# Attention in the mixer: softmax normalisation moved from the probability transposes to the output of the value products, with the two spare PSUM banks reassigned and the schedules of all four engines shifted

A Trainium2 kernel in raw Bass, reviewed for correctness before it was run.

## The reference

~~~python
import jax, jax.numpy as jnp
from jax import lax
import numpy as np
D_MODEL = 1024
BATCH = 1
SEQ = 512
DEPTH = 2
CTX_LEN = 256
GRID_W = 64
HEAD_DIM = 64
A_HEADS = 6
A_KV_HEADS = 2
B_HEADS = 6
B_KV_HEADS = 2
C_GROUPS = 4
C_GROUP_DIM = 64
A_Q = A_HEADS * HEAD_DIM
A_KV = A_KV_HEADS * HEAD_DIM
B_Q = B_HEADS * HEAD_DIM
B_KV = B_KV_HEADS * HEAD_DIM
C_WIDTH = C_GROUPS * C_GROUP_DIM
MIX_WIDTH = A_Q + B_Q + C_WIDTH
D_IN = A_Q + 2 * A_KV + B_Q + 2 * B_KV + C_WIDTH
WINDOW = 128
BLOCK = 128
D_FF = 2816
ROPE_THETA = 10000.0
NORM_EPS = 1e-6
N_MOD = 9
NEG_INF = -1e30
kernel_name = "hybrid_window_axial_fourier_macaron_dit"
def rms_norm(x, g):
    xf = x.astype(jnp.float32)
    y = xf * lax.rsqrt(jnp.mean(xf * xf, axis=-1, keepdims=True) + NORM_EPS)
    return (y * g.astype(jnp.float32)).astype(x.dtype)
def modulate(x, shift, scale):
    return x * (1 + scale) + shift
def swiglu(x, w_gate, w_up, w_down):
    return (jax.nn.silu(x @ w_gate) * (x @ w_up)) @ w_down
def axial_rope_angles(length):
    t = jnp.arange(length)
    row = (t // GRID_W).astype(jnp.float32)
    col = (t % GRID_W).astype(jnp.float32)
    half = HEAD_DIM // 2
    inv = ROPE_THETA ** (-jnp.arange(0, half, 2, dtype=jnp.float32) / half)
    return row[:, None] * inv, col[:, None] * inv
def _rotate_half(x, ang):
    n2 = x.shape[-1] // 2
    cos = jnp.cos(ang)[:, None, :]
    sin = jnp.sin(ang)[:, None, :]
    x1, x2 = x[..., :n2], x[..., n2:]
    return jnp.concatenate([x1 * cos - x2 * sin, x2 * cos + x1 * sin], axis=-1)
def apply_axial_rope(x, ang_row, ang_col):
    xf = x.astype(jnp.float32)
    half = HEAD_DIM // 2
    out = jnp.concatenate([_rotate_half(xf[..., :half], ang_row),
                           _rotate_half(xf[..., half:], ang_col)], axis=-1)
    return out.astype(x.dtype)
def split_mixer_inputs(u):
    bn, length = u.shape[:2]
    sizes = (A_Q, A_KV, A_KV, B_Q, B_KV, B_KV, C_WIDTH)
    idx = [int(i) for i in np.cumsum(sizes)[:-1]]
    qa, ka, va, qb, kb, vb, uf = jnp.split(u, idx, axis=-1)
    heads = lambda t: t.reshape(bn, length, -1, HEAD_DIM)
    return heads(qa), heads(ka), heads(va), heads(qb), heads(kb), heads(vb), uf
def window_attention_latent(q, k, v, k_ctx, v_ctx, sink):
    bn, length = q.shape[:2]
    nb = length // BLOCK
    g = A_HEADS // A_KV_HEADS
    span = BLOCK + 2 * WINDOW
    scale = HEAD_DIM ** -0.5
    qb = q.reshape(bn, nb, BLOCK, A_KV_HEADS, g, HEAD_DIM)
    pad = ((0, 0), (WINDOW, WINDOW), (0, 0), (0, 0))
    kp, vp = jnp.pad(k, pad), jnp.pad(v, pad)
    def band(t):
        return jnp.concatenate(
            [t[:, s:s + length].reshape(bn, nb, BLOCK, A_KV_HEADS, HEAD_DIM) for s in (0, BLOCK, 2 * BLOCK)],
            axis=2)
    kb, vb = band(kp), band(vp)
    s_band = jnp.einsum('bnqkgd,bnskd->bnkgqs', qb, kb, preferred_element_type=jnp.float32) * scale
    s_ctx = jnp.einsum('bnqkgd,bskd->bnkgqs', qb, k_ctx, preferred_element_type=jnp.float32) * scale
    qpos = jnp.arange(nb)[:, None, None] * BLOCK + jnp.arange(BLOCK)[None, :, None]
    kpos = jnp.arange(nb)[:, None, None] * BLOCK - WINDOW + jnp.arange(span)[None, None, :]
    valid = (jnp.abs(kpos - qpos) <= WINDOW) & (kpos >= 0) & (kpos < length)
    s_band = jnp.where(valid[None, :, None, None], s_band, NEG_INF)
    sink_l = jnp.broadcast_to(sink.astype(jnp.float32).reshape(1, 1, A_KV_HEADS, g, 1, 1),
                              s_band.shape[:-1] + (1,))
    p = jax.nn.softmax(jnp.concatenate([s_band, s_ctx, sink_l], axis=-1), axis=-1)
    lc = k_ctx.shape[1]
    p_band = p[..., :span].astype(v.dtype)
    p_ctx = p[..., span:span + lc].astype(v.dtype)
    o = (jnp.einsum('bnkgqs,bnskd->bnqkgd', p_band, vb)
         + jnp.einsum('bnkgqs,bskd->bnqkgd', p_ctx, v_ctx))
    return o.reshape(bn, length, A_Q)
def global_attention_latent(q, k, v, k_ctx, v_ctx):
    bn, length = q.shape[:2]
    nb = length // BLOCK
    g = B_HEADS // B_KV_HEADS
    scale = HEAD_DIM ** -0.5
    qb = q.reshape(bn, nb, BLOCK, B_KV_HEADS, g, HEAD_DIM).transpose(1, 0, 2, 3, 4, 5)
    def one_block(qblk):
        s_lat = jnp.einsum('bqkgd,bskd->bkgqs', qblk, k, preferred_element_type=jnp.float32) * scale
        s_ctx = jnp.einsum('bqkgd,bskd->bkgqs', qblk, k_ctx, preferred_element_type=jnp.float32) * scale
        p = jax.nn.softmax(jnp.concatenate([s_lat, s_ctx], axis=-1), axis=-1).astype(v.dtype)
        return (jnp.einsum('bkgqs,bskd->bqkgd', p[..., :length], v)
                + jnp.einsum('bkgqs,bskd->bqkgd', p[..., length:], v_ctx))
    o = lax.map(one_block, qb)
    return o.transpose(1, 0, 2, 3, 4, 5).reshape(bn, length, B_Q)
def ctx_attention(q, k, v, sink=None):
    bn, lc, hq, _ = q.shape
    hk = k.shape[2]
    g = hq // hk
    qg = q.reshape(bn, lc, hk, g, HEAD_DIM)
    s = jnp.einsum('bqkgd,bskd->bkgqs', qg, k, preferred_element_type=jnp.float32) * (HEAD_DIM ** -0.5)
    if sink is not None:
        sink_l = jnp.broadcast_to(sink.astype(jnp.float32).reshape(1, hk, g, 1, 1), s.shape[:-1] + (1,))
        s = jnp.concatenate([s, sink_l], axis=-1)
    p = jax.nn.softmax(s, axis=-1)[..., :lc].astype(v.dtype)
    o = jnp.einsum('bkgqs,bskd->bqkgd', p, v)
    return o.reshape(bn, lc, hq * HEAD_DIM)
def fourier_mix(u, w_four):
    bn, length = u.shape[:2]
    ug = u.astype(jnp.float32).reshape(bn, length, C_GROUPS, C_GROUP_DIM)
    f = jnp.fft.fft2(ug, axes=(1, 3), norm='ortho').real.astype(u.dtype)
    return jnp.einsum('blgc,gcd->blgd', f, w_four).reshape(bn, length, C_WIDTH)
def trunk_layer(h, hc, c, c_ctx, p, ang_row, ang_col, update_ctx):
    mod = (jax.nn.silu(c) @ p['w_ada'] + p['b_ada'])[:, None, :]
    mod_c = jax.nn.silu(c_ctx) @ p['w_ada'] + p['b_ada']
    s1, sc1, g1, s2, sc2, g2, s3, sc3, g3 = jnp.split(mod, N_MOD, axis=-1)
    s1c, sc1c, g1c, s2c, sc2c, g2c, s3c, sc3c, g3c = jnp.split(mod_c, N_MOD, axis=-1)
    h = h + 0.5 * g1 * swiglu(modulate(rms_norm(h, p['g_ffn1']), s1, sc1), p['w1_gate'], p['w1_up'], p['w1_down'])
    hc = hc + 0.5 * g1c * swiglu(modulate(rms_norm(hc, p['g_ffn1']), s1c, sc1c), p['w1_gate'], p['w1_up'], p['w1_down'])
    qa, ka, va, qb, kb, vb, uf = split_mixer_inputs(modulate(rms_norm(h, p['g_mix']), s2, sc2) @ p['w_in'])
    qa_c, ka_c, va_c, qb_c, kb_c, vb_c, uf_c = split_mixer_inputs(
        modulate(rms_norm(hc, p['g_mix']), s2c, sc2c) @ p['w_in'])
    qb, kb = rms_norm(qb, p['g_qn']), rms_norm(kb, p['g_kn'])
    qb_c, kb_c = rms_norm(qb_c, p['g_qn']), rms_norm(kb_c, p['g_kn'])
    qa, ka = apply_axial_rope(qa, ang_row, ang_col), apply_axial_rope(ka, ang_row, ang_col)
    qb, kb = apply_axial_rope(qb, ang_row, ang_col), apply_axial_rope(kb, ang_row, ang_col)
    o = jnp.concatenate([
        window_attention_latent(qa, ka, va, ka_c, va_c, p['sink']),
        global_attention_latent(qb, kb, vb, kb_c, vb_c),
        fourier_mix(uf, p['w_four']),
    ], axis=-1) @ p['w_out']
    h = h + g2 * o
    h = h + 0.5 * g3 * swiglu(modulate(rms_norm(h, p['g_ffn2']), s3, sc3), p['w2_gate'], p['w2_up'], p['w2_down'])
    if update_ctx:
        oc = jnp.concatenate([
            ctx_attention(qa_c, ka_c, va_c, p['sink']),
            ctx_attention(qb_c, kb_c, vb_c),
            fourier_mix(uf_c, p['w_four']),
        ], axis=-1) @ p['w_out']
        hc = hc + g2c * oc
        hc = hc + 0.5 * g3c * swiglu(modulate(rms_norm(hc, p['g_ffn2']), s3c, sc3c),
                                     p['w2_gate'], p['w2_up'], p['w2_down'])
    return h, hc
def setup_inputs(seed: int = 0) -> dict:
    key = jax.random.key(seed)
    ks = jax.random.split(key, 24)
    f32 = jnp.float32
    nrm = lambda k, shape, s: jax.random.normal(k, shape, f32) * s
    gain = lambda k, shape: 1.0 + 0.02 * jax.random.normal(k, shape, f32)
    D, L = DEPTH, D_MODEL
    return {
        'x': nrm(ks[0], (BATCH, SEQ, D_MODEL), 1.0),
        'c': nrm(ks[1], (BATCH, D_MODEL), 1.0),
        'ctx': nrm(ks[2], (BATCH, CTX_LEN, D_MODEL), 1.0),
        'c_ctx': nrm(ks[3], (D_MODEL,), 1.0),
        'w_ada': nrm(ks[4], (D, L, N_MOD * L), 0.5 * L ** -0.5),
        'b_ada': nrm(ks[5], (D, N_MOD * L), 0.01),
        'g_ffn1': gain(ks[6], (D, L)),
        'g_mix': gain(ks[7], (D, L)),
        'g_ffn2': gain(ks[8], (D, L)),
        'w_in': nrm(ks[9], (D, L, D_IN), L ** -0.5),
        'g_qn': gain(ks[10], (D, HEAD_DIM)),
        'g_kn': gain(ks[11], (D, HEAD_DIM)),
        'sink': nrm(ks[12], (D, A_HEADS), 0.5),
        'w_four': nrm(ks[13], (D, C_GROUPS, C_GROUP_DIM, C_GROUP_DIM), C_GROUP_DIM ** -0.5),
        'w_out': nrm(ks[14], (D, MIX_WIDTH, L), MIX_WIDTH ** -0.5),
        'w1_gate': nrm(ks[15], (D, L, D_FF), L ** -0.5),
        'w1_up': nrm(ks[16], (D, L, D_FF), L ** -0.5),
        'w1_down': nrm(ks[17], (D, D_FF, L), D_FF ** -0.5),
        'w2_gate': nrm(ks[18], (D, L, D_FF), L ** -0.5),
        'w2_up': nrm(ks[19], (D, L, D_FF), L ** -0.5),
        'w2_down': nrm(ks[20], (D, D_FF, L), D_FF ** -0.5),
        'g_final': gain(ks[21], (L,)),
    }
def reference(x, c, ctx, c_ctx, w_ada, b_ada, g_ffn1, g_mix, g_ffn2, w_in, g_qn, g_kn, sink, w_four,
              w_out, w1_gate, w1_up, w1_down, w2_gate, w2_up, w2_down, g_final):
    length = x.shape[1]
    ang_row, ang_col = axial_rope_angles(length)
    h, hc = x, ctx
    for l in range(DEPTH):
        p = {
            'w_ada': w_ada[l], 'b_ada': b_ada[l], 'g_ffn1': g_ffn1[l], 'g_mix': g_mix[l], 'g_ffn2': g_ffn2[l],
            'w_in': w_in[l], 'g_qn': g_qn[l], 'g_kn': g_kn[l], 'sink': sink[l], 'w_four': w_four[l],
            'w_out': w_out[l], 'w1_gate': w1_gate[l], 'w1_up': w1_up[l], 'w1_down': w1_down[l],
            'w2_gate': w2_gate[l], 'w2_up': w2_up[l], 'w2_down': w2_down[l],
        }
        h, hc = trunk_layer(h, hc, c, c_ctx, p, ang_row, ang_col, update_ctx=(l < DEPTH - 1))
    return rms_norm(h, g_final)
_drawn_inputs = setup_inputs
def setup_inputs(seed=0):
    import zlib
    import numpy as np
    out = dict(_drawn_inputs(seed))
    spreads = {}
    factors = {'ctx': 2.857,
     'b_ada': 5.073,
     'g_ffn1': 8.0,
     'g_mix': 8.0,
     'g_ffn2': 8.0,
     'g_qn': 8.0,
     'g_kn': 8.0,
     'sink': 8.0,
     'g_final': 2.748}
    for name, (base, spread) in spreads.items():
        noise = np.random.default_rng([zlib.crc32(name.encode()), seed]).standard_normal(out[name].shape)
        drawn = base * np.exp(spread * noise) if base else spread * noise
        out[name] = __import__('jax').numpy.asarray(drawn.astype(out[name].dtype))
    for name, factor in factors.items():
        out[name] = (out[name] * factor).astype(out[name].dtype)
    return out
~~~

## The kernel before

This version passed the check below.

Parts that the change does not touch are left out, as marked.

~~~python
from contextlib import ExitStack
import numpy as np
import concourse.bass as bass
from concourse import mybir
F32 = mybir.dt.float32
F32R = mybir.dt.float32r
BF16 = mybir.dt.bfloat16
ALU = mybir.AluOpType
ACT = mybir.ActivationFunctionType
AX = mybir.AxisListType
P = 128
D_MODEL, SEQ, CTX, DEPTH, D_FF = 1024, 512, 256, 2, 2816
GRID_W, HD, N_MOD = 64, 64, 9
NORM_EPS, NEG_INF, ROPE_THETA = 1e-6, -1e30, 10000.0
TOK = SEQ + CTX
KD = D_MODEL // P
NF = D_FF // P
GROUPS = 2
GF = NF // GROUPS
W_IN_TILES, W_OUT_TILES = 12, 8
FFN_TILES = 2 * NF + GROUPS * KD
SCALE = float(HD) ** -0.5
ADA_COLS = 384
ADA_UNITS = N_MOD * D_MODEL // ADA_COLS
UNITS_PER_STAGE = ADA_UNITS // 3
FIRST_UNITS = 6
UC = ADA_COLS // P
MODC = N_MOD * KD
KB, QB, KA, QA, VA, VB, UF = 0, (1, 2, 3), 4, (5, 6, 7), 8, 9, (10, 11)
ROPED = 8
P_RING, LAG = 3, 2
# ... lines 32 to 84 left out
def build(nc, x_t, ctx_t, c_cols, w_ada, b_ada, gains, g_final, qk_gain, sink, w_in, w_four, w_out,
# ... lines 86 to 89 left out
    with ctx:
        sem_of = {}
        def sem(name):
            sem_of[name] = ctx.enter_context(nc.semaphore(name))
# ... lines 94 to 172 left out
        scratch = nc.dram_tensor("qk_parts", [8, 2, P, TOK], F32).ap()
        ring = [ctx.enter_context(nc.psum_tensor(f"ring{i}", [P, 1024], F32)) for i in range(2)]
        side = ctx.enter_context(nc.psum_tensor("side", [P, 1024], F32))
        bank = [ctx.enter_context(nc.psum_tensor(f"bank{i}", [P, 512], F32)) for i in range(2)]
# ... lines 177 to 190 left out
        std_done, inv_done, vec_ready = sem("std_done"), sem("inv_done"), sem("vec_ready")
        rdiag_lat, rdiag_ctx = sem("rdiag_lat"), sem("rdiag_ctx")
        rstd_lat, rstd_ctx = sem("rstd_lat"), sem("rstd_ctx")
        t1_ready, mod_done, x_ready = sem("t1_ready"), sem("mod_done"), sem("x_ready")
        pos_loaded = sem("pos_loaded")
        tab_loaded, wf_zeroed, wf_loaded = sem("tab_loaded"), sem("wf_zeroed"), sem("wf_loaded")
        evac_done, four_mm, four_ready = sem("evac_done"), sem("four_mm"), sem("four_ready")
        v_turned, vhi_done, v_ready = sem("v_turned"), sem("vhi_done"), sem("v_ready")
        f1_done, v1_even, v1_odd = sem("f1_done"), sem("v1_even"), sem("v1_odd")
        f2_done = sem("f2_done")
        bn_done, bstd_done, brstd_done, unorm_done = sem("bn_done"), sem("bstd_done"), sem("brstd_done"), sem("unorm_done")
        sqh_done, rot_done, rope_done, qhi_done, qlo_done = sem("sqh_done"), sem("rot_done"), sem("rope_done"), sem("qhi_done"), sem("qlo_done")
        stored = [sem("stored_even"), sem("stored_odd")]
        stack_loaded = [sem("stack_loaded_even"), sem("stack_loaded_odd")]
        sc_done, max_done, nm_ready, exp_done = sem("sc_done"), sem("max_done"), sem("nm_ready"), sem("exp_done")
        tot_done, inv_ready, diag_done = sem("tot_done"), sem("inv_ready"), sem("diag_done")
        sink_exp_done = sem("sink_exp_done")
        p_turned, pth_done, pt_ready, pv_done = sem("p_turned"), sem("pth_done"), sem("pt_ready"), sem("pv_done")
        corr_done, osum_done, ohi_done, olo_done = sem("corr_done"), sem("osum_done"), sem("ohi_done"), sem("olo_done")
        fhi_done, flo_done = sem("fhi_done"), sem("flo_done")
        out_ready, out_stored = sem("out_ready"), sem("out_stored")
        CONSTS = 11
        def slot_free(eng, r, i=None, first=0):
            if r < 2:
                return
            name, value = plan.release[r - 2]
            if i is None:
                eng.wait_ge(sem_of[name], value)
            else:
                step = plan.release[r][1] - value
                assert plan.release[r][0] == name
                eng.wait_ge(sem_of[name], (i - first) * step + value)
        def tile_sizes(s):
            return ([KD] * (W_IN_TILES + W_OUT_TILES) if s["kind"] == "mix"
                    else ([KD] * 2 * GF + [GF] * KD) * GROUPS)
        NK = [nk for s in stages for nk in tile_sizes(s)]
        N_TILES = len(NK)
        def out_counts(layer):
            before = sum(len(score_tiles(l)) // 3 for l in range(layer))
            per = len(score_tiles(layer)) // 6
            return before + per, before + 2 * per
        block = ctx.enter_context(nc.Block())
        @block.sync
        def _(sp):
# ... lines 235 to 255 left out
            for s in stages:
                layer, n = s["layer"], s["n"]
                if s["kind"] == "mix":
# ... lines 259 to 273 left out
                    def load_stack(z):
# ... lines 275 to 280 left out
                        if z >= 2:
                            sp.wait_ge(sc_done, s["scores"] + len(s["tiles"]) // 4 * (z - 1))
                        rows = slice(kv * HD, kv * HD + HD)
                        for half in range(2):
# ... lines 285 to 337 left out
        def _(pool):
            pool.memset(ones[:], 1.0).then_inc(consts_ready, 1)
            pool.memset(head_ones[:], 0.0).then_inc(consts_ready, 1)
            pool.memset(ident[:], 0.0).then_inc(consts_ready, 1)
            pool.memset(ident_b[:], 0.0).then_inc(consts_ready, 1)
            pool.memset(band_mask[:], 0.0).then_inc(consts_ready, 1)
# ... lines 344 to 356 left out
            def ada_ctx(u):
                for k in range(1, KD):
                    pool.wait_ge(ada_prod_done, u * KD + k + 1)
                    if k == 1:
                        if not isinstance(u, int) or u > 0:
                            pool.wait_ge(ada_turned, u)
                        pool.tensor_tensor(ada_acc[:, 1], ada_tmp[:, 0], ada_tmp[:, 1], ALU.add).then_inc(ada_ctx_done, 2)
                    else:
                        pool.wait_ge(ada_ctx_done, u * KD + k)
                        pool.tensor_tensor(ada_acc[:, 1], ada_acc[:, 1], ada_tmp[:, k % 2], ALU.add).then_inc(ada_ctx_done, 1)
            def sum_squares(n, width):
                for d in range(KD - 1):
# ... lines 369 to 373 left out
                    else:
                        pool.wait_ge(acc_done, (KD - 1) * n + d)
                        pool.tensor_tensor(acc[:, 0:width], acc[:, 0:width], sq[:, d % 2, 0:width], ALU.add).then_inc(acc_done, 1)
            sum_squares(0, TOK)
            for s in stages:
                layer, n, ow = s["layer"], s["n"], s["out_width"]
                if s["kind"] == "mix":
# ... lines 381 to 383 left out
                    for q in range(8):
# ... lines 385 to 388 left out
                        if width == TOK:
                            pool.tensor_copy(roped[:, sl, SEQ:TOK], un[:, sl, SEQ:TOK])
                        pool.tensor_tensor(rot[:, sl], rot[:, sl], rope_tab[:, 1], ALU.mult).then_inc(rope_done, 1)
                        pool.wait_ge(rope_done, 2 * g + 1)
                        pool.tensor_tensor(roped[:, sl, 0:SEQ], rot[:, sl], ucos[:, sl], ALU.add).then_inc(rope_done, 1)
                    def rest_out(k):
                        b, kv, q, g = s["tiles"][3 * k]
                        tr = s["scores"] // 3 + k
                        here, cols = slice(kv * HD, kv * HD + HD), slice(q * P, (q + 1) * P)
                        pool.wait_ge(ohi_done, tr + 1)
                        pool.wait_ge(diag_done, s["scores"] + min(3 * k + 9, len(s["tiles"])))
                        if k >= 1:
                            pool.wait_ge(olo_done, tr)
                        pool.tensor_tensor(xl[here, 3 * b:3 * b + 3, cols], osum[here, k % 2].rearrange("p (g q) -> p g q", q=P),
                                           xh[here, 3 * b:3 * b + 3, cols].bitcast(F32), ALU.subtract).then_inc(olo_done, 1)
                    for i, (b, kv, q, g) in enumerate(s["tiles"]):
                        si = s["scores"] + i
                        if i == 0:
                            pool.wait_ge(f1_done, 6 * (layer + 1))
                        if g == 0 and i >= 9:
                            rest_out(i // 3 - 3)
                            pool.wait_ge(olo_done, si // 3 - 2)
                        if g == 0 and i >= 6:
                            pool.wait_ge(p_turned, si - 3)
                        pool.wait_ge(inv_ready, si + 1)
                        pool.tensor_scalar(diag[:, i // 3 % 2, g], ident[:], row_inv[:, i % 8:i % 8 + 1], None,
                                           ALU.mult).then_inc(diag_done, 1)
                    for k in range(len(s["tiles"]) // 3 - 3, len(s["tiles"]) // 3):
                        rest_out(k)
                    pool.wait_ge(olo_done, (s["scores"] + len(s["tiles"])) // 3)
                    sum_squares(n + 1, ow)
                    continue
                for g in range(GROUPS):
                    u0, nu = plan.ada.get((n, g), (0, 0))
                    if nu:
                        if u0 == 0:
                            ada_ctx(0)
                        with pool.Fori(max(u0, 1), u0 + nu) as i:
                            ada_ctx(i)
                sum_squares(n + 1, ow)
        def act_w_in(act, s, split_hi):
            layer, t = s["layer"], s["t"]
            e0, q0 = W_IN_TILES * layer, 8 * layer
            act.preload_act_table(ACT.Sqrt)
            def round_qk(q):
                width = w_in_width(layer, q)
                act.wait_ge(rope_done, 2 * (q0 + q) + 2)
                if q0 + q >= 2:
                    act.wait_ge(stored[q % 2], 32 * ((q0 + q) // 2))
                act.activation(qkh[:, q % 2, 0:width], roped[:, q % 2, 0:width], ACT.Copy).then_inc(qhi_done, 1)
            def head_std(j):
                width = w_in_width(layer, j)
                act.wait_ge(bn_done, 4 * layer + j - KB + 1)
                if 4 * layer + j - KB >= 1:
                    act.wait_ge(unorm_done, 4 * layer + j - KB)
                act.activation(rstd[:, 0:width], side[:, 0:width], ACT.Sqrt, bias=eps[:], scale=1.0 / HD).then_inc(bstd_done, 1)
            def round_values(b):
                for half, (a, n_) in enumerate(((0, 4), (4, 2))):
# ... lines 447 to 451 left out
            for j in range(W_IN_TILES):
# ... lines 453 to 456 left out
                if j == 2:
                    act.wait_ge(four_mm, layer + 1)
                    act.activation(four[:].rearrange("p c n -> p (c n)"), bank[0][:, 0:4 * P], ACT.Copy).then_inc(four_ready, 1)
                if j == UF[1]:
                    round_values(0)
                act.wait_ge(mm_done, tt + 1)
                if j in UF:
                    act.activation(uf[:, j % 2, 0:width], ring[j % 2][:, 0:width], ACT.Copy).then_inc(evac_done, 1)
                else:
                    if j >= 2:
# ... lines 467 to 480 left out
        def act_fourier(act, layer):
            for blk in (0, 2, 4):
                act.wait_ge(f1_done, 6 * layer + blk + 1)
                act.activation(v1[:, blk].rearrange("p c n -> p (c n)"), bank[0][:, 0:4 * P], ACT.Copy).then_inc(v1_even, 1)
            for c in range(2):
                wd = w_in_width(layer, UF[0])
                act.wait_ge(f2_done, 2 * layer + c + 1)
                act.activation(xh[:, 6 + c, 0:wd], side[:, 0:wd], ACT.Copy).then_inc(fhi_done, 1)
        @block.scalar
        def _(act):
            def split_hi(t, slot, nk):
# ... lines 492 to 495 left out
                if not isinstance(t, int) or t >= 2:
                    act.wait_ge(mm_done, t - 1)
                act.activation(whi[:, slot, 0:nk * P], raw[:, slot, 0:nk * P], ACT.Copy).then_inc(whi_ready, 1)
            def ada_products(u, ks):
                if ks[0] == 0:
                    act.wait_ge(ada_loaded, (u + 1) * 16)
                for k in ks:
                    if not isinstance(u, int) or u * KD + k >= 2:
                        act.wait_ge(ada_ctx_done, u * KD + (k - 1))
                    act.activation(ada_tmp[:, k % 2], ada_buf[:, k], ACT.Copy, scale=scond[:, 1, k:k + 1]).then_inc(ada_prod_done, 1)
            def square(n, d, width):
                if d >= 2:
                    act.wait_ge(acc_done, (KD - 1) * n + d - 1)
                act.activation(sq[:, d % 2, 0:width], h[:, d, 0:width], ACT.Square).then_inc(sq_done, 1)
            def norm(n, width, layer, stage):
# ... lines 511 to 513 left out
                blocks = width // P
                act.activation(rms[:, 0:blocks], side[:, 0:blocks], ACT.Sqrt, bias=eps[:], scale=1.0 / D_MODEL).then_inc(std_done, 1)
                if width == TOK:
                    act.wait_ge(inv_done, n + 1)
# ... lines 518 to 535 left out
            for u in range(FIRST_UNITS):
                act.wait_ge(ada_row_mm, u + 1)
                if u >= 2:
                    act.wait_ge(first_turned, u - 1)
                act.activation(ada_rows[:, u % 2], bank[u % 2][0:2, 0:ADA_COLS], ACT.Copy).then_inc(ada_row_read, 1)
                if u == 0:
                    act.wait_ge(h_loaded, 32)
# ... lines 543 to 546 left out
            act.wait_ge(more_loaded, 16 * 5)
            act.activation(sinks8[:], sinks[:], ACT.Copy, scale=1.0 / SCALE).then_inc(sink_ready, 1)
            split_hi(0, 0, NK[0])
            norm(0, TOK, 0, 0)
            for s in stages:
                layer, n, width, ow = s["layer"], s["n"], s["width"], s["out_width"]
                t = s["t"]
                if s["kind"] == "mix":
                    act_w_in(act, s, split_hi)
                    tiles = s["tiles"]
                    for i in range(len(tiles) + LAG + 6):
                        if i == 2:
                            act_fourier(act, layer)
                        j = i - LAG
                        if 0 <= j < len(tiles):
                            b, kv, q, g = tiles[j]
                            sj, tr = s["scores"] + j, (s["scores"] + j) // 3
                            nb = len(key_blocks(b, q)) + 2
                            act.wait_ge(p_turned, sj + 1)
                            if g == 0 and j // 3 >= 2:
                                act.wait_ge(pv_done, tr - 1)
                            act.activation(pth[:, j // 3 % 2, 0:nb, g * P:(g + 1) * P],
                                           side[:, 0:nb * P].rearrange("p (n q) -> p n q", q=P), ACT.Copy).then_inc(pth_done, 1)
                        k = i - LAG - 6
                        if k >= 0 and k % 3 == 0 and k // 3 < len(tiles) // 3:
                            b, kv, q, g = tiles[k]
                            tr = s["scores"] // 3 + k // 3
                            here, there = slice(kv * HD, kv * HD + HD), slice((1 - kv) * HD, (1 - kv) * HD + HD)
                            act.wait_ge(pv_done, tr + 1)
                            act.activation(corr[here, k // 3 % 2], bank[k // 3 % 2][there, 0:3 * P], ACT.Copy).then_inc(corr_done, 1)
                        if i < len(tiles):
                            b, kv, q, g = tiles[i]
                            si = s["scores"] + i
                            lo = SEQ - P * len(key_blocks(b, q))
                            act.wait_ge(nm_ready, si + 1)
                            if i == 2:
                                act.wait_ge(f1_done, 6 * (layer + 1))
                            if i >= P_RING:
                                act.wait_ge(p_turned, si - P_RING + 1)
                            act.activation(prob[:, i % P_RING, lo:TOK], ring[(s["r"] + W_IN_TILES + i) % 2][:, lo:TOK], ACT.Exp,
                                           bias=neg_max[:, i % 4:i % 4 + 1], scale=SCALE,
                                           accum_out=row_sum[:, i % 4:i % 4 + 1]).then_inc(exp_done, 1)
                            if b == 0:
                                sc = 6 * layer + 3 * kv + g
                                act.activation(sink_exp[:, i % 4:i % 4 + 1], sinks[:, sc:sc + 1], ACT.Exp,
                                               bias=neg_max[:, i % 4:i % 4 + 1], scale=1.0).then_inc(sink_exp_done, 1)
                        k = i - LAG - 7
                        if k >= 0 and k % 3 == 0 and k // 3 < len(tiles) // 3:
                            b, kv, q, g = tiles[k]
                            tr = s["scores"] // 3 + k // 3
                            here = slice(kv * HD, kv * HD + HD)
                            act.wait_ge(osum_done, tr + 1)
                            act.activation(xh[here, 3 * b:3 * b + 3, q * P:(q + 1) * P],
                                           osum[here, k // 3 % 2].rearrange("p (g q) -> p g q", q=P), ACT.Copy).then_inc(ohi_done, 1)
                    act.preload_act_table(ACT.Sqrt)
                    for d in range(W_OUT_TILES):
                        tt = t + W_IN_TILES + d + 1
                        split_hi(tt, tt % 2, NK[tt])
                        act.wait_ge(resid_done, s["resid"] + d + 1)
                        square(n + 1, d, ow)
                    norm(n + 1, stages[n + 1]["width"], layer, 2)
                    continue
                for g in range(GROUPS):
                    p0 = s["pairs"] + g * GF
                    def pair(tt, f, pi, nk_next, split=True, u=None):
                        if split:
                            split_hi(tt + 1, 1, KD)
# ... lines 614 to 622 left out
                        act.wait_ge(prod_done, pi + 1)
                        act.activation(ah[:, f, 0:width], atmp[:, 0:width], ACT.Copy).then_inc(ahi_done, 1)
                    u0, nu = plan.ada.get((n, g), (0, 0))
                    act.preload_act_table(ACT.Silu)
# ... lines 627 to 656 left out
        def dve_w_in(dve, s, split_lo):
            layer, t = s["layer"], s["t"]
            e0, q0 = W_IN_TILES * layer, 8 * layer
            def head_norm_rope(j):
                sl, width = j % 2, w_in_width(layer, j)
                if j < KA:
# ... lines 663 to 667 left out
                    dve.scalar_tensor_tensor(out=un[:, sl, 0:width], in0=un[:, sl, 0:width], scalar=qkg[:, kq:kq + 1],
                                             in1=rstd[:, 0:width], op0=ALU.mult, op1=ALU.mult).then_inc(unorm_done, 1)
                    dve.wait_ge(unorm_done, b + 1)
                dve.wait_ge(evac_done, e0 + j + 1)
                if j == 0:
                    dve.wait_ge(tab_loaded, 16 * (layer + 1))
                dve.stream_shuffle(rot[:, sl], un[:, sl, 0:SEQ], [i ^ 16 for i in range(32)])
                dve.tensor_tensor(ucos[:, sl], un[:, sl, 0:SEQ], rope_tab[:, 0], ALU.mult).then_inc(rot_done, 1)
            def rest_qk(q):
                width = w_in_width(layer, q)
# ... lines 678 to 699 left out
        def dve_fourier(dve, layer):
            for blk in (1, 3, 5):
                dve.wait_ge(f1_done, 6 * layer + blk + 1)
                dve.tensor_copy(v1[:, blk].rearrange("p c n -> p (c n)"), bank[1][:, 0:4 * P]).then_inc(v1_odd, 1)
            for c in range(2):
                wd = w_in_width(layer, UF[0])
                dve.wait_ge(fhi_done, 2 * layer + c + 1)
                dve.tensor_tensor(xl[:, 6 + c, 0:wd], side[:, 0:wd], xh[:, 6 + c, 0:wd].bitcast(F32), ALU.subtract).then_inc(flo_done, 1)
        def dve_attention(dve, s):
            layer, tiles = s["layer"], s["tiles"]
            sinks_before = len(tiles) // 2 and sum(len(score_tiles(l)) // 2 for l in range(layer))
            for i in range(len(tiles) + LAG + 6):
                if i == 2:
                    dve_fourier(dve, layer)
                if i < len(tiles):
                    b, kv, q, g = tiles[i]
                    si = s["scores"] + i
                    lo = SEQ - P * len(key_blocks(b, q))
                    dve.wait_ge(sc_done, si + 1)
                    dve.reduce_max(row_max[:, i % 2:i % 2 + 1], ring[(s["r"] + W_IN_TILES + i) % 2][:, lo:TOK], AX.X).then_inc(max_done, 1)
                    dve.wait_ge(max_done, si + 1)
                    m, nm = row_max[:, i % 2:i % 2 + 1], neg_max[:, i % 4:i % 4 + 1]
                    if b == 0:
                        if i == 0:
                            dve.wait_ge(sink_ready, 1)
                        sc = 6 * layer + 3 * kv + g
                        dve.tensor_scalar(nm, m, sinks8[:, sc:sc + 1], -SCALE, ALU.max, ALU.mult).then_inc(nm_ready, 1)
                    else:
                        dve.tensor_scalar(nm, m, -SCALE, None, ALU.mult).then_inc(nm_ready, 1)
                j = i - 1
                if 0 <= j < len(tiles):
                    b, kv, q, g = tiles[j]
                    sj = s["scores"] + j
                    tot = row_sum[:, j % 4:j % 4 + 1]
                    dve.wait_ge(exp_done, sj + 1)
                    if b == 0:
                        dve.wait_ge(sink_exp_done, sinks_before + j + 1)
                        dve.tensor_tensor(row_tot[:, j % 2:j % 2 + 1], tot, sink_exp[:, j % 4:j % 4 + 1], ALU.add).then_inc(tot_done, 1)
                        dve.wait_ge(tot_done, sinks_before + j + 1)
                        tot = row_tot[:, j % 2:j % 2 + 1]
                    if j >= 8:
                        dve.wait_ge(diag_done, sj - 7)
                    dve.reciprocal(row_inv[:, j % 8:j % 8 + 1], tot).then_inc(inv_ready, 1)
                j = i - LAG
                if 0 <= j < len(tiles):
                    b, kv, q, g = tiles[j]
                    sj = s["scores"] + j
                    nb = len(key_blocks(b, q)) + 2
                    dve.wait_ge(pth_done, sj + 1)
                    part = slice(g * P, (g + 1) * P)
                    dve.tensor_tensor(ptl[:, j // 3 % 2, 0:nb, part], side[:, 0:nb * P].rearrange("p (n q) -> p n q", q=P),
                                      pth[:, j // 3 % 2, 0:nb, part].bitcast(F32), ALU.subtract).then_inc(pt_ready, 1)
                k = i - LAG - 6
                if k >= 0 and k % 3 == 0 and k // 3 < len(tiles) // 3:
                    b, kv, q, g = tiles[k]
                    tr = s["scores"] // 3 + k // 3
                    here = slice(kv * HD, kv * HD + HD)
                    dve.wait_ge(corr_done, tr + 1)
                    if k >= 6:
                        dve.wait_ge(olo_done, tr - 1)
                    o = osum[here, k // 3 % 2]
                    dve.tensor_tensor(o, bank[k // 3 % 2][here, 0:3 * P], corr[here, k // 3 % 2], ALU.add).then_inc(osum_done, 1)
        @block.vector
        def _(dve):
            def split_lo(t, slot, nk):
                dve.wait_ge(whi_ready, t + 1)
                dve.tensor_tensor(wlo[:, slot, 0:nk * P], raw[:, slot, 0:nk * P], whi[:, slot, 0:nk * P].bitcast(F32),
                                  ALU.subtract).then_inc(wlo_ready, 1)
            def ada_lat(u, ks):
                for k in ks:
                    if k == 0:
                        dve.wait_ge(ada_loaded, (u + 1) * 16)
                        if not isinstance(u, int) or u > 0:
                            dve.wait_ge(ada_turned, u)
                        dve.tensor_scalar(ada_acc[:, 0], ada_buf[:, 0], scond[:, 0, 0:1], None, ALU.mult).then_inc(ada_lat_done, 1)
                    else:
                        dve.wait_ge(ada_lat_done, u * KD + k)
                        dve.scalar_tensor_tensor(out=ada_acc[:, 0], in0=ada_buf[:, k], scalar=scond[:, 0, k:k + 1],
                                                 in1=ada_acc[:, 0], op0=ALU.mult, op1=ALU.add).then_inc(ada_lat_done, 1)
            def ada_reduce(u):
                dve.wait_ge(ada_turned, u + 1)
                for c in range(2):
                    dve.tensor_reduce(ada_sum[:, c], bank[c][:, 0:ADA_COLS].rearrange("p (n k) -> p n k", k=P), AX.X,
                                      ALU.add).then_inc(ada_red_done, 1)
                dve.wait_ge(ada_red_done, u * 4 + 4)
                for c in range(2):
                    cols = bass.ds((u + FIRST_UNITS) * UC, UC)
                    dve.tensor_tensor(modv[:, c, cols], ada_sum[:, c], bias_ada[:, cols], ALU.add).then_inc(ada_red_done, 1)
            def gates(n, layer, stage, units, gate_scale):
                dve.wait_ge(ada_red_done, 2 + 4 * (units - FIRST_UNITS))
# ... lines 790 to 792 left out
                for c in range(2):
                    dve.tensor_scalar(vec_gate[:, c], modv[:, c, col + 2 * KD:col + 3 * KD], gate_scale, None,
                                      ALU.mult).then_inc(gate_ready, 1)
                dve.wait_ge(gate_ready, 2 * (n + 1))
            def norm(n, width, layer, stage, units):
                if layer is not None:
                    dve.wait_ge(ada_red_done, 2 + 4 * (units - FIRST_UNITS if n > 0 else 0))
                    col = MODC * layer + 3 * KD * stage
                    for c in range(2):
                        dve.scalar_tensor_tensor(out=vec_scale[:, c], in0=modv[:, c, col + KD:col + 2 * KD], scalar=1.0,
                                                 in1=gain[:, 3 * layer + stage], op0=ALU.add, op1=ALU.mult).then_inc(vec_ready, 1)
                    if n > 0:
                        gates(n, layer, stage, units, 1.0 if stage == 1 else 0.5)
# ... lines 806 to 814 left out
                if layer is None:
                    for d in range(KD):
                        dve.scalar_tensor_tensor(out=h[:, d, 0:SEQ], in0=h[:, d, 0:SEQ], scalar=gain_final[:, d:d + 1],
                                                 in1=side[:, 0:SEQ], op0=ALU.mult, op1=ALU.mult).then_inc(out_ready, 1)
                    return
                for d in range(KD + 1):
# ... lines 821 to 847 left out
            for c in range(2):
                dve.tensor_tensor(modv[:, c, 0:FIRST_UNITS * UC], ring[1][:, 0:2 * FIRST_UNITS * UC].rearrange("p (m c) -> p c m", c=2)[:, c],
                                  bias_ada[:, 0:FIRST_UNITS * UC], ALU.add).then_inc(ada_red_done, 1)
            norm(0, TOK, 0, 0, None)
            for s in stages:
# ... lines 853 to 863 left out
                for g in range(GROUPS):
                    p0 = s["pairs"] + g * GF
                    def pair(tt, f, pi, nk_next, split=True, u=None):
                        if split:
                            split_lo(tt + 1, 1, KD)
# ... lines 869 to 874 left out
                        dve.wait_ge(mm_done, tt + 2)
                        dve.tensor_tensor(atmp[:, 0:width], sil[:, 0:width], ring[1][:, 0:width], ALU.mult).then_inc(prod_done, 1)
                        dve.wait_ge(ahi_done, pi + 1)
                        dve.tensor_tensor(al[:, f, 0:width], atmp[:, 0:width], ah[:, f, 0:width].bitcast(F32),
# ... lines 879 to 906 left out
        def pe_mixer(pe, s, product, product_pair):
# ... lines 908 to 976 left out
            r += W_IN_TILES
            def scores(i):
                b, kv, q, g = tiles[i]
                keys = key_blocks(b, q)
                lo = SEQ - P * len(keys)
                z = i // (len(tiles) // 4)
                out = ring[(r + i) % 2]
# ... lines 984 to 986 left out
                query = q2[:, z % 2, g, q * P:(q + 1) * P]
                if keys:
                    k0 = keys[0] * P
                    edges = []
                    if b == 0:
                        if keys[0] == q - 1:
                            edges.append((0, lo))
                        if keys[-1] == q + 1:
                            edges.append((1, SEQ - P))
                    for part in range(2):
                        pe.matmul(out[:, lo:SEQ], query, k2[:, z % 2, part, k0:k0 + SEQ - lo], start=(part == 0),
                                  stop=(part == 1 and not edges))
                    for m, (e, col) in enumerate(edges):
                        pe.matmul(out[:, col:col + P], ident_b[:], band_mask[:, e], start=False, stop=(m == len(edges) - 1))
                for part in range(2):
                    last = pe.matmul(out[:, SEQ:TOK], query, k2[:, z % 2, part, SEQ:TOK], start=(part == 0), stop=(part == 1))
                last.then_inc(sc_done, 1)
            def turn_probs(i):
                b, kv, q, g = tiles[i]
                si = s["scores"] + i
                nb = len(key_blocks(b, q)) + 2
                lo = TOK - nb * P
                pe.wait_ge(diag_done, si + 1)
                if i >= 1:
                    pe.wait_ge(pt_ready, si)
                else:
                    pe.wait_ge(flo_done, 2 * layer + 2)
                for m in range(nb):
                    last = pe.matmul(side[:, m * P:(m + 1) * P], prob[:, i % P_RING, lo + m * P:lo + (m + 1) * P],
                                     diag[:, i // 3 % 2, g], start=True, stop=True)
                last.then_inc(p_turned, 1)
            def weigh_values(k, part):
                b, kv, q, g = tiles[3 * k]
                tr = s["scores"] // 3 + k
                keys = key_blocks(b, q) + [4, 5]
                if part == 0:
                    pe.wait_ge(pt_ready, s["scores"] + 3 * k + 3)
                    pe.wait_ge(v_ready, 4 * (layer + 1))
                    if k >= 2:
                        pe.wait_ge(osum_done, tr - 1)
                for m in range(len(keys) * part // 3, len(keys) * (part + 1) // 3):
                    for pt in (pth, ptl):
                        last = pe.matmul(bank[k % 2][:, 0:3 * P], v2[:, b, keys[m], kv * P:(kv + 1) * P], pt[:, k % 2, m, :],
                                         start=(m == 0 and pt is pth), stop=(m == len(keys) - 1 and pt is ptl))
                if part == 2:
                    last.then_inc(pv_done, 1)
            for i in range(len(tiles) + LAG + 3):
                if i == 2:
                    fourier()
                if i < len(tiles):
                    scores(i)
                if 0 <= i - LAG < len(tiles):
                    turn_probs(i - LAG)
                k, part = divmod(i - LAG - 3, 3)
                if 0 <= k < len(tiles) // 3:
                    weigh_values(k, part)
            r += len(tiles)
            ready = dict(zip((0, 3), out_counts(layer)))
            ready[6] = 2 * layer + 2
            for d in range(W_OUT_TILES):
                slot_free(pe, r + d)
                pe.wait_ge(wlo_ready, t + d + 1)
                product(ring[(r + d) % 2], d % 2, KD, xh, xl, s["out_width"], order=[6, 7, 0, 1, 2, 3, 4, 5],
                        k_wait=(lambda k: pe.wait_ge(flo_done if k == 6 else olo_done, ready[k]) if k in ready else None) if d == 0 else None)
        @block.tensor
        def _(pe):
            def product(out, slot, nk, xs_hi, xs_lo, width, done=None, k_wait=None, order=None):
                order = order or list(range(nk))
                for i, k in enumerate(order):
                    if k_wait:
                        k_wait(k)
                    w_h, w_l = whi[:, slot, k * P:(k + 1) * P], wlo[:, slot, k * P:(k + 1) * P]
                    for m, (w, x) in enumerate(((w_h, xs_hi), (w_h, xs_lo), (w_l, xs_hi))):
                        for a, b in spans(width):
                            last = pe.matmul(out[:, a:b], w, x[:, k, a:b], start=(i == 0 and m == 0),
                                             stop=(i == nk - 1 and m == 2))
                last.then_inc(mm_done, 1)
            def product_pair(n, tt, width):
                for u in range(2):
                    pe.wait_ge(wlo_ready, tt + u + 1)
                for k in range(KD):
                    pe.wait_ge(x_ready, KD * n + k + 1)
                    for u in range(2):
                        w_h, w_l = whi[:, u, k * P:(k + 1) * P], wlo[:, u, k * P:(k + 1) * P]
                        for m, (w, x) in enumerate(((w_h, xh), (w_h, xl), (w_l, xh))):
                            for a, b in spans(width):
                                last = pe.matmul(ring[u][:, a:b], w, x[:, k, a:b], start=(k == 0 and m == 0),
                                                 stop=(k == KD - 1 and m == 2))
                        if k == KD - 1:
# ... lines 1076 to 1083 left out
            def spread_rstd(n, width):
                pe.wait_ge(rdiag_lat, n + 1)
                pe.matmul(side[:, 0:SEQ], ones[:], rstd[:, 0:SEQ], start=True, stop=True).then_inc(rstd_lat, 1)
                if width == TOK:
                    pe.wait_ge(rdiag_ctx, n + 1)
                    pe.matmul(side[:, SEQ:TOK], ones[:], rstd[:, SEQ:TOK], start=True, stop=True).then_inc(rstd_ctx, 1)
            def ada_turn(u):
                pe.wait_ge(ada_lat_done, (u + 1) * KD)
# ... lines 1092 to 1205 left out
def kernel(**inputs):
# ... lines 1207 to 1215 left out
    arrays = {
# ... lines 1217 to 1223 left out
        "qk_gain": c(np.tile(np.stack([a["g_qn"], a["g_kn"]], 1).reshape(DEPTH * 2, HD), (1, 2)).T),
# ... lines 1225 to 1233 left out
    args = {k: nc.dram_tensor(k, v.shape, mybir.dt.from_np(v.dtype), kind="ExternalInput").ap() for k, v in arrays.items()}
    out = nc.dram_tensor("out", (P, KD, SEQ), F32, kind="ExternalOutput").ap()
# ... lines 1236 to 1239 left out
~~~

## The change

Each probability tile used to be turned by a matrix product with diag(1/row sum), which put the reciprocal and the diagonal on the path to the turn. The new version turns the raw exponentials with `pe.transpose` against `ident`, and spreads the reciprocals over all partitions with one product of `ones` and the three diagonals of a triple. That product goes to `bank[1]`, the value products go to `bank[0]`, and the Vector engine multiplies the summed output by the spread reciprocals. The output steps on ScalarE and VectorE move one trip earlier, and the value work is spread around the turns on TensorE.

~~~diff
--- before.py
+++ after.py
@@ -205,8 +205,9 @@
         sc_done, max_done, nm_ready, exp_done = sem("sc_done"), sem("max_done"), sem("nm_ready"), sem("exp_done")
         tot_done, inv_ready, diag_done = sem("tot_done"), sem("inv_ready"), sem("diag_done")
         sink_exp_done = sem("sink_exp_done")
         p_turned, pth_done, pt_ready, pv_done = sem("p_turned"), sem("pth_done"), sem("pt_ready"), sem("pv_done")
+        oadd_done = sem("oadd_done")
         corr_done, osum_done, ohi_done, olo_done = sem("corr_done"), sem("osum_done"), sem("ohi_done"), sem("olo_done")
         fhi_done, flo_done = sem("fhi_done"), sem("flo_done")
         out_ready, out_stored = sem("out_ready"), sem("out_stored")
         CONSTS = 11
@@ -408,9 +409,9 @@
                         if g == 0 and i >= 9:
                             rest_out(i // 3 - 3)
                             pool.wait_ge(olo_done, si // 3 - 2)
                         if g == 0 and i >= 6:
-                            pool.wait_ge(p_turned, si - 3)
+                            pool.wait_ge(pv_done, si // 3 - 1)
                         pool.wait_ge(inv_ready, si + 1)
                         pool.tensor_scalar(diag[:, i // 3 % 2, g], ident[:], row_inv[:, i % 8:i % 8 + 1], None,
                                            ALU.mult).then_inc(diag_done, 1)
                     for k in range(len(s["tiles"]) // 3 - 3, len(s["tiles"]) // 3):
@@ -566,15 +567,15 @@
                             if g == 0 and j // 3 >= 2:
                                 act.wait_ge(pv_done, tr - 1)
                             act.activation(pth[:, j // 3 % 2, 0:nb, g * P:(g + 1) * P],
                                            side[:, 0:nb * P].rearrange("p (n q) -> p n q", q=P), ACT.Copy).then_inc(pth_done, 1)
-                        k = i - LAG - 6
+                        k = i - LAG - 5
                         if k >= 0 and k % 3 == 0 and k // 3 < len(tiles) // 3:
                             b, kv, q, g = tiles[k]
                             tr = s["scores"] // 3 + k // 3
                             here, there = slice(kv * HD, kv * HD + HD), slice((1 - kv) * HD, (1 - kv) * HD + HD)
                             act.wait_ge(pv_done, tr + 1)
-                            act.activation(corr[here, k // 3 % 2], bank[k // 3 % 2][there, 0:3 * P], ACT.Copy).then_inc(corr_done, 1)
+                            act.activation(corr[here, k // 3 % 2], bank[0][there, 0:3 * P], ACT.Copy).then_inc(corr_done, 1)
                         if i < len(tiles):
                             b, kv, q, g = tiles[i]
                             si = s["scores"] + i
                             lo = SEQ - P * len(key_blocks(b, q))
@@ -589,9 +590,9 @@
                             if b == 0:
                                 sc = 6 * layer + 3 * kv + g
                                 act.activation(sink_exp[:, i % 4:i % 4 + 1], sinks[:, sc:sc + 1], ACT.Exp,
                                                bias=neg_max[:, i % 4:i % 4 + 1], scale=1.0).then_inc(sink_exp_done, 1)
-                        k = i - LAG - 7
+                        k = i - LAG - 6
                         if k >= 0 and k % 3 == 0 and k // 3 < len(tiles) // 3:
                             b, kv, q, g = tiles[k]
                             tr = s["scores"] // 3 + k // 3
                             here = slice(kv * HD, kv * HD + HD)
@@ -748,18 +749,20 @@
                     dve.wait_ge(pth_done, sj + 1)
                     part = slice(g * P, (g + 1) * P)
                     dve.tensor_tensor(ptl[:, j // 3 % 2, 0:nb, part], side[:, 0:nb * P].rearrange("p (n q) -> p n q", q=P),
                                       pth[:, j // 3 % 2, 0:nb, part].bitcast(F32), ALU.subtract).then_inc(pt_ready, 1)
-                k = i - LAG - 6
+                k = i - LAG - 5
                 if k >= 0 and k % 3 == 0 and k // 3 < len(tiles) // 3:
                     b, kv, q, g = tiles[k]
                     tr = s["scores"] // 3 + k // 3
                     here = slice(kv * HD, kv * HD + HD)
                     dve.wait_ge(corr_done, tr + 1)
                     if k >= 6:
                         dve.wait_ge(olo_done, tr - 1)
                     o = osum[here, k // 3 % 2]
-                    dve.tensor_tensor(o, bank[k // 3 % 2][here, 0:3 * P], corr[here, k // 3 % 2], ALU.add).then_inc(osum_done, 1)
+                    dve.tensor_tensor(o, bank[0][here, 0:3 * P], corr[here, k // 3 % 2], ALU.add).then_inc(oadd_done, 1)
+                    dve.wait_ge(oadd_done, tr + 1)
+                    dve.tensor_tensor(o, o, bank[1][here, 0:3 * P], ALU.mult).then_inc(osum_done, 1)
         @block.vector
         def _(dve):
             def split_lo(t, slot, nk):
                 dve.wait_ge(whi_ready, t + 1)
@@ -1005,42 +1008,47 @@
                 b, kv, q, g = tiles[i]
                 si = s["scores"] + i
                 nb = len(key_blocks(b, q)) + 2
                 lo = TOK - nb * P
-                pe.wait_ge(diag_done, si + 1)
+                pe.wait_ge(exp_done, si + 1)
                 if i >= 1:
                     pe.wait_ge(pt_ready, si)
                 else:
                     pe.wait_ge(flo_done, 2 * layer + 2)
                 for m in range(nb):
-                    last = pe.matmul(side[:, m * P:(m + 1) * P], prob[:, i % P_RING, lo + m * P:lo + (m + 1) * P],
-                                     diag[:, i // 3 % 2, g], start=True, stop=True)
+                    last = pe.transpose(side[:, m * P:(m + 1) * P], prob[:, i % P_RING, lo + m * P:lo + (m + 1) * P], ident[:])
                 last.then_inc(p_turned, 1)
             def weigh_values(k, part):
                 b, kv, q, g = tiles[3 * k]
                 tr = s["scores"] // 3 + k
                 keys = key_blocks(b, q) + [4, 5]
                 if part == 0:
                     pe.wait_ge(pt_ready, s["scores"] + 3 * k + 3)
                     pe.wait_ge(v_ready, 4 * (layer + 1))
-                    if k >= 2:
-                        pe.wait_ge(osum_done, tr - 1)
-                for m in range(len(keys) * part // 3, len(keys) * (part + 1) // 3):
+                    pe.wait_ge(diag_done, s["scores"] + 3 * k + 3)
+                    if k >= 1:
+                        pe.wait_ge(osum_done, tr)
+                    pe.matmul(bank[1][:, 0:3 * P], ones[:], diag[:, k % 2].rearrange("p g q -> p (g q)"), start=True, stop=True)
+                    return
+                for m in range(len(keys) * (part - 1) // 3, len(keys) * part // 3):
                     for pt in (pth, ptl):
-                        last = pe.matmul(bank[k % 2][:, 0:3 * P], v2[:, b, keys[m], kv * P:(kv + 1) * P], pt[:, k % 2, m, :],
+                        last = pe.matmul(bank[0][:, 0:3 * P], v2[:, b, keys[m], kv * P:(kv + 1) * P], pt[:, k % 2, m, :],
                                          start=(m == 0 and pt is pth), stop=(m == len(keys) - 1 and pt is ptl))
-                if part == 2:
+                if part == 3:
                     last.then_inc(pv_done, 1)
             for i in range(len(tiles) + LAG + 3):
                 if i == 2:
                     fourier()
                 if i < len(tiles):
                     scores(i)
+                k, step = divmod(i - LAG - 3, 3)
+                weigh = 0 <= k < len(tiles) // 3
+                if weigh and step > 0:
+                    weigh_values(k, 2 * step - 1)
                 if 0 <= i - LAG < len(tiles):
                     turn_probs(i - LAG)
-                k, part = divmod(i - LAG - 3, 3)
-                if 0 <= k < len(tiles) // 3:
-                    weigh_values(k, part)
+                if weigh and step < 2:
+                    weigh_values(k, 2 * step)
             r += len(tiles)
             ready = dict(zip((0, 3), out_counts(layer)))
             ready[6] = 2 * layer + 2
             for d in range(W_OUT_TILES):
~~~

## The check

The check is the build for the chip, then a run in the instruction-level simulator with its race detector on. The run must end, and the outputs must be finite and agree with the reference within bounds. The ways it can end:

A. it passes
B. a data race: two accesses to the same memory (SBUF, PSUM or DRAM) that nothing orders, a PSUM bank conflict among them
C. a semaphore race: a wait that different increments can meet, or an increment or clear that is not ordered with a wait and can change what the wait sees
D. deadlock or hang: instructions wait on each other for ever, whether the build finds the cycle, the simulator stops, or the run times out
E. NaN or inf turns up in an output or on the way
F. wrong values: finite, but they differ from the reference by more than the check allows
G. a read of memory that was never written or still holds another tile's data, or an access out of bounds
H. the build refuses the kernel: no space, an operand or instruction that the hardware rules do not allow, or a check of the builder such as low-precision accumulation
I. the chip stops the program with an error

## The review, before the run

Below, T is the number of tiles in a layer, a triple k is tiles 3k to 3k+2, and counts are taken within one layer.

**Arithmetic.** `ones` times `diag[:, k % 2]` puts row_inv of (g, q) in column g*128+q on every partition. This matches the `(g q)` layout of `osum`. The hi and lo parts now split exponentials of at most 1, so precision does not fall.

**Operands.**
- The product is 384 columns wide, which fits one bank.
- Each Vector instruction has one PSUM input.
- The dtypes are not shown. The split of `side` into `pth` and `ptl` implies fp32 `prob`, `diag` and `ident`. `rstd` is read without a bitcast and multiplied with `ones`, so `ones` is fp32 too. An fp32 transpose into fp32 `side` is then legal.

**Parts.** Part 0 is at PE trip 3k+5, parts 1 and 2 at 3k+6, part 3 at 3k+7. Context queries have two keys: part 1 is empty, part 2 takes m=0 and part 3 takes m=1. So `start`, `stop` and `last` are all met. The PE loop ends at i=T+4, which is part 3 of the last triple.

**`bank[0]` and `bank[1]`, now single-buffered.**
- Part 0 waits `osum_done` >= tr, meaning triple k-1 has been multiplied. That second Vector instruction is the last reader of both banks.
- DVE reads `bank[1]` after `corr_done`, which follows `pv_done`, which follows the `ones` product in PE order.
- ACT and DVE reads of `bank[0]` are ordered by `corr_done`.
- `bank[1]` is now first written at trip 5 rather than 8. The Fourier readers are finished by then, because `turn_probs(0)` waits `flo_done`.

**`diag`.** Its reader is now part 0. Pool waits `pv_done` >= si//3-1, which is triple i//3-2 finished. Part 0 waits `diag_done` for 3k+3. Across layers, pool's `f1_done` wait at i == 0 covers slots 0 and 1.

**`prob`.** The turn waits `exp_done` si+1. ACT reuse still waits `p_turned` si-2.

**Weakened chain, the place of least trust.** `p_turned` used to imply `diag_done` and `inv_ready`, and so covered reuse of `row_sum[i % 4]` and `sink_exp[i % 4]`.
- It no longer implies `diag_done` for the turned tile, and exp(i) also waits `nm_ready` si+1.
- DVE issues that instruction at trip i, after the reciprocal of tile i-4 at trip i-3, so the order holds by in-order completion on DVE.
- The passing version already relies on such order: `stream_shuffle(rot…)` carries no increment and is followed by `ucos` with `rot_done`.
- `neg_max` reuse is covered because the reciprocal of tile i-2 waits `exp_done` first.

**`osum` and `corr`.** `oadd_done` is incremented once per triple and waited at tr+1, which guards the in-place multiply. `osum_done` is still one per triple. Slot reuse waits `olo_done` tr-1. `corr` reuse follows from pv(k) waiting for osum(k-1).

**`pth`/`ptl` and `side`.** `pv_done` tr-1 and `pt_ready` si still guard them.

**Deadlock.**
- Part 0 of k+1 (PE trip 3k+8) needs osum(k), at DVE trip 3k+7.
- osum(k) needs corr(k) at ACT trip 3k+7, which needs pv(k) at PE trip 3k+7. Part 3 is issued there before `turn_probs(3k+5)`, on which ACT's earlier `pth` step waits.
- osum(k) also needs rest_out(k-2), at pool i=3k+3. That needs ohi(k-2) at ACT trip 3k+2 and reciprocals through DVE trip 3k+3.
- Pool at i=3k needs pv(k-2), at PE trip 3k+1.
- Every edge points backwards. In the tail, osum is at T+4 and ohi at T+5, both inside loops that reach T+7.

**Uninitialised reads.** Transposes read only columns lo to TOK, which exp wrote. The multiply reads columns that `ones` wrote in the same triple.

Chances: A 87%, B 4%, C 1%, D 2%, E 1%, F 2%, G 0.5%, H 2%, I 0.5%.
Forecast: A.

## The result

The version passed the check.

## Which parts matter

Each of these was run through the same check:

- the change without its part at lines 752 to 761 (from `k = i - LAG - 6`) of the kernel before: gave wrong values ("output 0 (1, 512, 1024): relative error 3.530e-01 (under 2e-2 is asked for); farthest at (0, 397, 954): 2.7093167304992676 for -6.447726249694824")
- the change without its part at lines 1009 to 1016 (from `pe.wait_ge(diag_done, si + 1)`) of the kernel before: gave wrong values ("output 0 (1, 512, 1024): relative error 5.932e-02 (under 2e-2 is asked for); farthest at (0, 158, 297): -4.978424072265625 for -2.6090118885040283")
- the change without its part at lines 1025 to 1042 (from `if k >= 2:`) of the kernel before: failed with a data race ("RaceCondition: Single-core race (core 0) / WRITE(diag_115) without proper synchronization with prior op WRITE(diag_115) which is Pool instruction #183, but this WRITE is only synchronized with Pool instructions through #182. / Prior Instruction I-1213 :  PL TensorScalarPtr wait:S[inv_ready]>=1 out=[dt.float32@diag_115_set:[[768, 128], [1, 128]]] in=[dt.float32@ident_57_set:[[128, 128], [1, 128]], dt.float32@row_inv_79_set:[[8, 128], [1, 1]]] op0=AluOpType.mult reverse0=False op1=AluOpType.bypass reverse1=False apply_transpose=False is_tensor_scalar_addr=")

## Why

The version passes because the normalisation happens exactly once, each reused bank has one gate, and the new reader of `diag` also carries Pool's ordering.

**Normalised exactly once.** `turn_probs` now moves raw exponentials with `pe.transpose(..., ident[:])`. The only division is `dve.tensor_tensor(o, o, bank[1][here, 0:3 * P], ALU.mult)`.
- With the turn left as a product with `diag`, every attention output was divided twice, and the run gave a relative error of 5.932e-02.
- With the Vector part left as it was, the multiply was missing, and the run gave 3.530e-01. That run also read `bank[k // 3 % 2]`, which for odd triples is the bank of reciprocals. It does not separate the two causes.

**The layout of the reciprocals.** `ones` times three diagonal tiles puts the reciprocal of query q of head g in column g*128+q on every partition. `osum` is read back elsewhere as `"p (g q) -> p g q"`, so the multiply meets matching columns.

**`diag`: its readers and Pool's own writes.** Pool writes `diag[:, i // 3 % 2, g]`, so tile 6 returns to the bytes of tile 0. It now waits `pool.wait_ge(pv_done, si // 3 - 1)`.
- That wait is enough only because `weigh_values` part 0 waits `pe.wait_ge(diag_done, s["scores"] + 3 * k + 3)` before the `ones` product.
- PE runs that product before the part 3 that increments `pv_done`. So `pv_done` says both that the triple's diagonals were written and that they were read.
- With the old `weigh_values` kept, neither statement holds. The turn now waits `exp_done` and no longer `diag_done`, so for tiles 6 to 8 no semaphore path in the lines printed leads back to Pool's earlier write to the slot. From tile 9 on, `rest_out` makes Pool wait for `diag_done` itself.
- The detector stopped that run on `diag_115`: the later write was "only synchronized with Pool instructions through #182", one short of #183. The prior write waits `inv_ready` >= 1, which makes it tile 0 of layer 0.
- Program order on Pool did not count. Pool's old `p_turned` wait would no longer by itself say that `diag` was read, since a turn no longer reads `diag` (not run).

**Single-buffered banks.** Part 0 waits `pe.wait_ge(osum_done, tr)` for k >= 1. `osum_done` sits on the multiply, the last reader of `bank[1]` for triple k-1. The multiply waits through `oadd_done` for the add, the last reader of `bank[0]`. Had the increment stayed on the add, `bank[1]` could be overwritten under the multiply (not run). ScalarE's read of `bank[0]` comes earlier in the chain, through `corr_done`.

**The in-place multiply.** It reads what the add has just written, and `oadd_done` at `tr + 1` orders the two. Both occur once per triple.

**`row_sum[i % 4]`.** The path through `diag_done` no longer stands behind the `p_turned` wait of exp(i). One path that remains visible for every tile is `nm_ready`, incremented by a Vector instruction that comes after the old reader in DVE order. The pass shows that no race was reported here. It does not show whether that order or another wait satisfied the detector.

**What is not settled.** No run isolates Pool's new wait, the ScalarE shift, the `oadd_done` wait or the `osum_done` gate. The absence of deadlock rests on the pass and on the review's trip count.

## On a chip

The Trainium skill's page on the Vector engine reports measured stale reads between consecutive same-engine instructions with no semaphore. The add and the multiply are guarded by `oadd_done`, while the reuse of `row_sum` rests for most tiles, in the lines printed, on a later Vector instruction's increment. Nothing shown is a chip run, so agreement with the chip remains open.

## The review in hindsight

The forecast was right. The deciding steps were the bank gate ("meaning triple k-1 has been multiplied"), the `diag` entry ("Part 0 waits `diag_done` for 3k+3") and the check that the reciprocals land in the `(g q)` layout. The partial runs bear on the `diag` entry and on where the normalisation is applied: leaving out the `weigh_values` part raised a race on `diag`, and leaving out the turn part or the Vector part gave wrong values. No run isolates the bank gate. The review called the multiply the last reader of both banks; it reads `bank[1]` alone, and `bank[0]` is covered because the multiply waits for the add.

One thing was left unsaid. The review named the `row_sum` chain as least trusted and gave `diag` four short sentences, without saying what the `diag_done` wait does for Pool's own writes. The race in the partial run was between two Pool writes: that same wait, carried through `pv_done`, is also what orders Pool against itself at tiles 6 to 8, before `rest_out` begins to wait for `diag_done`. The code shows it, since the turn's wait changed from `diag_done` to `exp_done` and removed the earlier path. The conclusion was not affected.

The `row_sum` argument leaned on in-order completion on DVE, by analogy with `stream_shuffle`. The pass does not contradict it, but no run tests that step alone.

## What to carry to other kernels

When a wait is replaced by one on a different semaphore, list everything the old wait implied further down the chain, including the ordering of an engine's writes against its own earlier writes to a reused slot. In the partial run, program order on Pool did not satisfy the race detector; a semaphore path back to the earlier write was needed. When a scale factor moves from one stage to another, confirm that it is removed from the first and applied in the second with the same column order: both one-sided versions here ran to the end and gave wrong values.
